# A change to a kernel

A Trainium2 kernel in raw Bass. Each change is traced through the code before it is run; then its result is given, and at the end why.

## The inputs

From the reference program:

~~~python
D_MODEL = 1024
BATCH = 1
SEQ = 512
DEPTH = 2
DEC_BATCH = 8
DEC_SEQ = 4
PAST_LEN = 4096
PAGE_SIZE = 128
N_MIXERS = 2
N_CONV_LAYERS = (DEPTH + 1) // 2
N_GLA_LAYERS = DEPTH // 2
D_FF = ((8 * D_MODEL // 3 + 255) // 256) * 256
CONV_WIDTH = 31
GLA_HEADS = 4
GLA_DK = D_MODEL // 2 // GLA_HEADS
GLA_DV = D_MODEL // GLA_HEADS
GLA_DKT = GLA_HEADS * GLA_DK
GLA_DVT = GLA_HEADS * GLA_DV
GLA_GATE_RANK = 16
GLA_TAU = 16.0
GLA_CHUNK = 32
EPS = 1e-6
kernel_name = 'macaron_conformer_conv_gla_hybrid_step'
_drawn_inputs = setup_inputs
def setup_inputs(seed: int = 0) -> dict:
    key = jax.random.key(seed)
    ks = iter(jax.random.split(key, 32))
    nrm = lambda shape, scale: jax.random.normal(next(ks), shape, jnp.float32) * scale
    gain = lambda shape: 1.0 + 0.02 * jax.random.normal(next(ks), shape, jnp.float32)
    d_in = 2 * GLA_DKT + 2 * GLA_DVT + GLA_GATE_RANK
    return {
        'x_prompt': nrm((BATCH, SEQ, D_MODEL), 1.0),
        'x_sample': nrm((DEC_BATCH, DEC_SEQ, D_MODEL), 1.0),
        'state_conv': nrm((N_CONV_LAYERS, DEC_BATCH, CONV_WIDTH - 1, D_MODEL), 0.5),
        'state_gla': nrm((N_GLA_LAYERS, DEC_BATCH, GLA_HEADS, GLA_DK, GLA_DV), 1.0),
        'norm_ffn_pre': gain((DEPTH, D_MODEL)),
        'norm_mix': gain((DEPTH, D_MODEL)),
        'norm_ffn_post': gain((DEPTH, D_MODEL)),
        'norm_final': gain((D_MODEL,)),
        'ffn_w_gate': nrm((DEPTH, 2, D_MODEL, D_FF), D_MODEL ** -0.5),
        'ffn_w_up': nrm((DEPTH, 2, D_MODEL, D_FF), D_MODEL ** -0.5),
        'ffn_w_down': nrm((DEPTH, 2, D_FF, D_MODEL), D_FF ** -0.5),
        'conv_w_pw1': nrm((N_CONV_LAYERS, D_MODEL, 2 * D_MODEL), D_MODEL ** -0.5),
        'conv_b_pw1': nrm((N_CONV_LAYERS, 2 * D_MODEL), 0.02),
        'conv_w_dw': nrm((N_CONV_LAYERS, CONV_WIDTH, D_MODEL), CONV_WIDTH ** -0.5),
        'conv_b_dw': nrm((N_CONV_LAYERS, D_MODEL), 0.02),
        'conv_ln_g': gain((N_CONV_LAYERS, D_MODEL)),
        'conv_ln_b': nrm((N_CONV_LAYERS, D_MODEL), 0.02),
        'conv_w_pw2': nrm((N_CONV_LAYERS, D_MODEL, D_MODEL), D_MODEL ** -0.5),
        'conv_b_pw2': nrm((N_CONV_LAYERS, D_MODEL), 0.02),
        'gla_w_in': nrm((N_GLA_LAYERS, D_MODEL, d_in), D_MODEL ** -0.5),
        'gla_w_gate2': nrm((N_GLA_LAYERS, GLA_GATE_RANK, GLA_DKT), GLA_GATE_RANK ** -0.5),
        'gla_b_gate': nrm((N_GLA_LAYERS, GLA_DKT), 0.1),
        'gla_onorm_g': gain((N_GLA_LAYERS, GLA_DV)),
        'gla_w_out': nrm((N_GLA_LAYERS, GLA_DVT, D_MODEL), GLA_DVT ** -0.5),
    }
def setup_inputs(seed=0):
    import zlib
    import numpy as np
    out = dict(_drawn_inputs(seed))
    spreads = {}
    factors = {'norm_ffn_pre': 3.729,
     'norm_ffn_post': 5.102,
     'norm_final': 8.195,
     'conv_ln_g': 10.227,
     'conv_ln_b': 10.649,
     'gla_onorm_g': 55.718,
     'conv_b_pw1': 2.698,
     'conv_b_pw2': 7.193}
    for name, (base, spread) in spreads.items():
        noise = np.random.default_rng([zlib.crc32(name.encode()), seed]).standard_normal(out[name].shape)
        drawn = base * np.exp(spread * noise) if base else spread * noise
        out[name] = __import__('jax').numpy.asarray(drawn.astype(out[name].dtype))
    for name, factor in factors.items():
        out[name] = (out[name] * factor).astype(out[name].dtype)
    return out
~~~

## The kernel

This version passes the check below. Parts that the changes do not touch are left out, as marked.

~~~python
from contextlib import ExitStack
import concourse.bass as bass
from concourse import mybir
ALU = mybir.AluOpType
ACT = mybir.ActivationFunctionType
AX_X = mybir.AxisListType.X
F32 = mybir.dt.float32
F32R = mybir.dt.float32r
I32 = mybir.dt.int32
P = 128
RING = 4
AHEAD = 3
SLOT_K = 8
SLOT_W = 160
LN_EXP = "natural_log_exp_and_others"
def build(nc, x_prompt, x_sample, state_conv, state_gla, norm_ffn_pre, norm_mix, norm_ffn_post, norm_final,
# ... lines 17 to 19 left out
    _, SEQ, D = x_prompt.shape
    NB, DEC, _ = x_sample.shape
    NS = NB * DEC
    T = SEQ + NS
    HALF = T // 2
    M = D // P
    DFF = ffn_w_gate.shape[3]
    F = DFF // P
    TAPS = conv_w_dw.shape[1]
    HIST = TAPS - 1
    _, _, H, DK, DV = state_gla.shape
# ... lines 31 to 34 left out
    TT = SEQ // P
    VB = DV // P
# ... lines 37 to 42 left out
    with ctx:
# ... lines 44 to 55 left out
        XG = taken[0]
        xg_hi = sb("xg_hi", [P, M, T], F32R)
        xg_lo = sb("xg_lo", [P, M, T], F32R)
        HHI = taken[0]
        h_hi = sb("h_hi", [P, F, T], F32R)
        taken[0] += (HHI - taken[0]) % 512
        HLO = taken[0]
# ... lines 63 to 84 left out
        ident = sb("ident", [P, P])
# ... lines 86 to 92 left out
        C_ON = C_BG + H
        NPAR = C_ON + VB
        par = sb("par", [P, NPAR])
        wdw = sb("wdw", [P, TAPS * M])
# ... lines 97 to 103 left out
        BLK = T * 4
        A0, B0 = HHI + M * BLK, HLO + M * BLK
        FC, KH, COMBOS = F // 2, M // 2, 7
        B11, T1, B21, B22, T2, T4, T3 = range(COMBOS)
        PART = KH * HALF * 4
        xc_hi = at("xc_hi", [P, COMBOS, KH, HALF], F32R, XG)
        xc_lo = at("xc_lo", [P, COMBOS - 1, KH, HALF], F32R, A0)
        xc_raw = at("xc_raw", [P, COMBOS - 1, KH, HALF], F32, A0)
        xe_lo = at("xe_lo", [P, COMBOS, KH, HALF], F32R, A0)
        t3_lo = at("t3_lo", [P, KH, HALF], F32R, XG + COMBOS * PART)
        t3_raw = at("t3_raw", [P, KH, HALF], F32, XG + COMBOS * PART)
# ... lines 115 to 131 left out
        W_PLACES = [
            {"A": Place("w0a", 2, o, o + 2 * HS), "U": Place("w0u", 1, o + 4 * HS, None),
             "B": Place("w0b", 1, o + 5 * HS, o + 6 * HS), "C": Place("w0c", 2, o + 7 * HS, o + 9 * HS),
             "D": Place("w0d", 2, o + 11 * HS, o + 13 * HS)},
            {"A": Place("w1a", 2, EXTRA, EXTRA + 2 * HS), "U": Place("w1u", 1, REM, None),
             "B": Place("w1b", 1, EXTRA + 4 * HS, EXTRA + 5 * HS),
             "C": Place("w1c", 2, EXTRA + 6 * HS, EXTRA + 8 * HS),
             "D": Place("w1d", 2, REM + HS, REM + 3 * HS)}]
        ENTRY_PLACE = dict(W_PLACES[1], U=Place("weu", 1, HHI + 5 * BLK, None),
                           D=Place("wed", 2, HLO + 6 * BLK, HHI + 6 * BLK))
        NEXT_PLACE = dict(W_PLACES[0], A=Place("wna", 2, B0, B0 + 2 * HS), U=Place("wnu", 1, HLO + 5 * BLK, None))
        FIRST_PLACE = dict(W_PLACES[1], U=Place("wfu", 1, B0, None), D=Place("wfd", 2, B0 + HS, REM + 3 * HS))
        xin = at("xin", [P, TT + 1, D], F32, HHI)
        pin = at("pin", [P, P], F32, HLO)
        win = at("win", [P, 2, P], F32, HLO + 512)
        xin_sq = at("xin_sq", [P, 2, D], F32, HLO + 2048)
        xin_ss = at("xin_ss", [P, TT + 1], F32, HLO + 2048 + 8192)
        rdiag = at("rdiag", [P, TT + 1, P], F32, HLO + 4096 + 8192)
        xtok = at("xtok", [P, TT + 1, D], F32, XG)
        gain = at("gain", [P, D], F32, XG + 20480)
# ... lines 152 to 156 left out
        tail_out = at("tail_out", [P, D], F32, B0 + M * BLK + 8192)
        prod = at("prod", [P, NS, TAPS], F32, TA)
        hist_in = at("hist_in", [P, 2, 2, P], F32, REM)
        assert NS * TAPS <= 2 * T
# ... lines 161 to 164 left out
        DVE_TAPS = [TAPS - 1 - ACT_TAPS - n for n in PE_TAPS]
# ... lines 166 to 179 left out
        S = at("S", [P, 2, H, DV], F32, o)
# ... lines 181 to 213 left out
        ps = nc.alloc_psum_tensor("ps", [P, 8, BANK], F32)
        def bank_pair(pair):
            return ps[:, 2 * pair:2 * pair + 2, 0:HALF]
        def halves(ap):
            return ap.rearrange("p (c n) -> p c n", c=2)
        def sem(name):
            return ctx.enter_context(nc.semaphore(name))
# ... lines 221 to 227 stand in the diff
        s_xsq = sem("s_xsq")
        s_diag = sem("s_diag")
        s_r0 = sem("s_r0")
        s_par = sem("s_par")
        s_parc = sem("s_parc")
# ... lines 233 to 235 left out
        w_done = sem("w_done")
        u_init = sem("u_init")
# ... lines 238 to 265 left out
        x_split = sem("x_split")
# ... lines 267 to 360 left out
        SPLITS = {0: 0, 1: 1, 4: 2, 5: 3}
        BEGIN = 4
        NATURAL = tuple(range(M))
# ... lines 364 to 368 left out
        def fast_ffn(index, layer, which, q, e, r, order, plain=0):
# ... lines 370 to 392 left out
        f00 = fast_ffn(0, 0, 0, 0, 0, 0, (NATURAL, NATURAL), plain=BEGIN)
# ... lines 394 to 407 left out
        f00.next_sum, f10.next_sum = FastStage(), FastStage()
        f00.next_sum.e, f00.next_sum.squares = 1, 0
# ... lines 410 to 432 left out
        KV_PAIR = (PAIR_B, PAIR_A, PAIR_B, PAIR_A, PAIR_B, PAIR_A, PAIR_B, PAIR_B)
        KV_BEFORE = (None, None, 0, 1, 2, 3, 4, 6)
        def kv_place(s):
            pair = KV_PAIR[s // 4]
# ... lines 437 to 445 left out
        PRODUCTS = ((1, 3, "A", 0, B11), (5, 1, "C", 0, T1), (2, 0, "A", 1, B21), (6, 3, "C", 1, T2),
                    (3, 1, "D", 1, B22), (4, 2, "B", 0, T4), (7, 3, "D", 0, T3))
        LANES, HEAD = ((0, 2, 4, 6), (1, 3, 5)), 6
        gates_in, ups_in, narrow_in = {}, {}, {}
        def pair_at(g):
            if g in (f00.g0, f11.g0):
# ... lines 452 to 470 left out
        for s in (f00, f01, f10, f11):
            if s.plain:
                s0 = s.up.s0
                done = [s0 + 2 * s.plain - RING + (r - s0) % RING + 1 for r in range(RING)]
                last_use.update({(1, name): (w_done, s0 + 1) for name in "AUBC"})
                last_use[1, "D"] = (w_done, s0 + 3)
                last_use.update({(0, "A"): (w_done, s0 + 1 if s is f11 else done[0]), (0, "B"): (w_done, done[1]),
                                 (0, "C"): (w_done, max(done[1:3])), (0, "D"): (w_done, done[2])})
# ... lines 479 to 490 left out
        for name in "AUBCD":
            free_pair[f01.g0 + 1, name] = (w_done, pw2.s0 + (5 if name == "A" else 7))
        uses = {}
        for s in (f00, f01, f10, f11):
# ... lines 495 to 501 left out
        for s, s0 in ((f00, pw1.s0), (f10, gz.s0)):
# ... lines 503 to 510 left out
        for s in (f00, f01, f10, f11):
# ... lines 512 to 525 left out
        def moving(t, k, c):
            if t is xc_hi or t is xe_lo:
                return t[:, ((B11, T3), (B21, B22))[k // KH][c], k % KH, :]
            return t[:, k, c * HALF:(c + 1) * HALF]
# ... lines 530 to 532 left out
        def load_slot(sp, j, i, per, source):
            wait(sp, w_done, j + per * i - RING + 1)
            nk = source.shape[0] // P
            sp.dma_start(w_raw[j % RING][:, 0:nk, 0:P], source.rearrange("(k p) m -> p k m", p=P)).then_inc(
                w_loaded[j % RING], 16)
        def load_pair(sp, s, c, j):
# ... lines 539 to 546 left out
            if g == f00.g0 + FC - BEGIN + 1:
# ... lines 548 to 554 left out
            for name, rows in (("U", up[0:KH * P, col:col + P]), ("B", up[KH * P:, col:col + P])):
                sp.dma_start(place[name].raw[:, :, :], rows.rearrange("(k p) m -> p k m", p=P)
                             ).then_inc(p_up_in[b], 16)
        def load_fast(sp, s):
# ... lines 559 to 565 stand in the diff
                        load_pair(sp, s, 0, s.plain)
                for j in blocks(s, c):
                    if block_of(s, c, j) not in (f00.g0, f01.g0, f11.g0):
                        load_pair(sp, s, c, j)
                for u in range(M):
                    col = s.order[c][u] * P
                    for piece in range(2):
                        n, nk = narrow(s, c, u, piece), narrow_blocks(piece)
                        row = (FC * c + M * piece) * P
                        sp.wait_ge(*free_narrow[n])
                        sp.dma_start(narrow_place(s, c, u, piece).raw[:, 0:nk, :],
                                     down[row:row + nk * P, col:col + P].rearrange("(k p) m -> p k m", p=P)
                                     ).then_inc(narrow_in[n][0], 16)
        def load_square(sp, s, w, col0=0, blocks=M):
# ... lines 580 to 589 left out
        def low(dve, n, i=0, per=0):
            n, i = (n + per * i, 0) if isinstance(i, int) else (n, i)
            if n >= SLOTS:
                return
            dve.wait_ge(w_high, n + 1 + per * i)
            nc.vector.tensor_tensor(w_lo[n % RING][:, :, 0:P], w_raw[n % RING][:, :, 0:P],
                                    w_hi[n % RING][:, :, 0:P].bitcast(F32), ALU.subtract).then_inc(w_split, 1)
        def slot_products(pe, n, pair, a_hi, a_lo, nk=SLOT_K, k0=0, kt=SLOT_K, i=0, per=0, ready=None, halfway=None):
            pe.wait_ge(w_split, n + 1 + per * i)
            r = n % RING
            for k in range(nk):
                if ready is not None:
                    pe.wait_ge(ready[0], ready[1] + k + 1)
                if halfway is not None and k == nk // 2:
                    halfway()
# ... lines 605 to 614 stand in the diff
                    for c in range(2):
                        last = nc.tensor.matmul(
                            ps[:, 2 * pairs[j] + c, 0:HALF], w[(n + j) % RING][:, k, 0:P], moving(a, k, c),
                            start=(k == 0 and w is w_hi and a is a_hi), stop=(k == SLOT_K - 1 and a is a_lo))
                return last
            for k in range(SLOT_K):
                pe.wait_ge(*((ready[0], ready[1] + k + 1) if high_ready is None else
                             (high_ready[0], high_ready[1] + k + 1)))
                for j in range(len(pairs)):
                    if k == 0:
                        pe.wait_ge(w_split, n + j + 1)
                    products(k, j, ((w_hi, a_hi), (w_lo, a_hi)))
                    if between is None:
                        if high_ready is not None:
                            pe.wait_ge(ready[0], ready[1] + k + 1)
                        last = products(k, j, ((w_hi, a_lo),))
                        if k == SLOT_K - 1:
                            last.then_inc(w_done, 1)
                if between is not None:
                    between(k)
                    pe.wait_ge(ready[0], ready[1] + k + 1)
                    for j in range(len(pairs)):
                        last = products(k, j, ((w_hi, a_lo),))
                        if k == SLOT_K - 1:
                            last.then_inc(w_done, 1)
        def pe_stat(pe, e, pair):
            pe.wait_ge(s_acc, e)
            for c in range(2):
                last = nc.tensor.matmul(ps[:, 2 * pair + c, 0:HALF], ones[:, :], acc[:, c * HALF:(c + 1) * HALF],
# ... lines 644 to 647 left out
        def hist_bank(m):
            c, u = HIST_UNIT[m]
            return 2 * down_pair(f00, c, u + 1)
        def history_transposes(pe, m):
            n = NB // 2 * HIST
            pe.wait_ge(c_hist[m % 2], 32 * (m // 2 + 1))
            for b in range(2):
                last = nc.tensor.transpose(ps[:, hist_bank(m), b * n:(b + 1) * n],
                                           hist_in[0:n, m % 2, b, :], ident[0:n, 0:n])
            last.then_inc(c_tr, 1)
# ... lines 658 to 671 stand in the diff
                for t in range(TT):
                    nc.tensor.matmul(ps[:, bank, t * P:(t + 1) * P], ones[:, :], rdiag[:, t, :], start=True, stop=True)
                nc.tensor.matmul(ps[:, bank + 1, 0:NS], ones[:, :], rdiag[:, TT, 0:NS], start=True, stop=True).then_inc(
                    s_stat, 1)
            else:
                pe.wait_ge(evac, u0)
                pe_stat(pe, s.e, s.pairs[3])
            slot_products(pe, s0 + 2, s.pairs[2], xc_hi, xe_lo)
            if s is f00:
# ... lines 681 to 683 left out
            slot_products(pe, s0 + 3, s.pairs[3], xc_hi, xe_lo)
            for n in range(4, 2 * s.plain):
                pe.wait_ge(evac, u0 + s.pairs[0:4].index(s.pairs[n]) + 1)
                slot_products(pe, s0 + n, s.pairs[n], xc_hi, xe_lo)
        def pe_square(pe, s, a_hi, a_lo, ready, high_ready):
            wide_products(pe, s.s0, [(s.u0 + j) % 4 for j in range(2)], a_hi, a_lo, ready, high_ready)
            for j in range(2, M):
                pe.wait_ge(evac, s.u0 + j - 3)
                slot_products(pe, s.s0 + j, (s.u0 + j) % 4, a_hi, a_lo)
        def gain_col(q):
            return (q % 3 * 2 + q // 3) * M
        def act_entry_high(act, q, m):
            nc.scalar.activation(entry_rows(xc_hi, m), halves(x[:, m, :]), ACT.Copy,
                                 scale=par[:, gain_col(q) + m:gain_col(q) + m + 1]).then_inc(x_high, 1)
        def dve_entry_split(dve, q, m):
            dve.wait_ge(x_high, M * SPLITS[q] + m + 1)
            nc.vector.scalar_tensor_tensor(
                out=entry_rows(xe_lo, m), in0=halves(x[:, m, :]), scalar=par[:, gain_col(q) + m:gain_col(q) + m + 1],
                in1=entry_rows(xc_hi, m).bitcast(F32), op0=ALU.mult, op1=ALU.subtract).then_inc(x_split, 1)
        def act_x_high(act, unit, q, m):
            act.wait_ge(evac, unit + 1)
            if q < 6:
                nc.scalar.activation(xg_hi[:, m, :], x[:, m, :], ACT.Copy,
                                     scale=par[:, bass.ds(gain_col(q) + m, 1)]).then_inc(x_high, 1)
        def dve_x_split(dve, q, m):
            if q < 6:
                dve.wait_ge(x_high, M * SPLITS[q] + m + 1)
                nc.vector.scalar_tensor_tensor(
                    out=xg_lo[:, m, :], in0=x[:, m, :], scalar=par[:, bass.ds(gain_col(q) + m, 1)],
                    in1=xg_hi[:, m, :].bitcast(F32), op0=ALU.mult, op1=ALU.subtract).then_inc(x_split, 1)
        def pe_fast(pe, s):
            def one(g, which, k, t):
# ... lines 716 to 718 left out
                lo = t3_lo if combo == T3 else (xe_lo if s.plain else xc_lo)[:, combo]
                w = place.lo if t == 2 else place.hi
                a = lo[:, k, :] if t == 1 else xc_hi[:, combo, k, :]
                last = nc.tensor.matmul(ps[:, bank, 0:HALF], w[:, KH * half + k, :], a,
# ... lines 723 to 727 left out
            def product(g, which, ks, ready=None):
                for k in ks:
                    if ready is not None:
                        pe.wait_ge(xc_low, ready[k])
# ... lines 732 to 755 left out
            for c in range(2):
# ... lines 757 to 759 left out
                for j in blocks(s, c):
# ... lines 761 to 767 left out
                    else:
                        pe.wait_ge(evac, s.first.u0 + 6 + 2 * j)
                        if s is f00:
                            pe.wait_ge(c_tre, 6)
                    if c == 0 and j == 0:
                        for which in (0, 1):
                            inputs(g, which)
                            product(g, which, every, ready=early)
                        for which in (2, 3, 4, 5):
                            inputs(g, which)
                            product(g, which, every[:-1], ready=late)
                        pe.wait_ge(evac, u0)
                        pe_stat(pe, s.e, 2)
                        for which in (2, 3, 4, 5):
                            product(g, which, every[-1:], ready=late)
# ... lines 783 to 801 left out
                for u in range(M):
                    pair = down_pair(s, c, u)
# ... lines 804 to 824 left out
        def act_pair_high(act, g, name):
# ... lines 826 to 832 left out
            else:
                act.wait_ge(p_sum, 4 * g + 4)
                if g == f01.g0:
                    act.wait_ge(w_done, gz.s0)
            nc.scalar.activation(place.hi[:, :, :], place.raw[:, :, :], ACT.Copy).then_inc(p_high, 1)
        def act_narrow_high(act, s, c, u, piece):
            n, place, nk = narrow(s, c, u, piece), narrow_place(s, c, u, piece), narrow_blocks(piece)
            act.wait_ge(*narrow_in[n])
            nc.scalar.activation(place.hi[:, 0:nk, :], place.raw[:, 0:nk, :], ACT.Copy).then_inc(d_high, 1)
        def act_entry_scale(act, q, i):
            nc.scalar.activation(xc_raw[:, T1, i, :], x[:, i, 0:HALF], ACT.Copy,
                                 scale=par[:, gain_col(q) + i:gain_col(q) + i + 1])
            nc.scalar.activation(t3_raw[:, i, :], x[:, KH + i, HALF:T], ACT.Copy,
                                 scale=par[:, gain_col(q) + KH + i:gain_col(q) + KH + i + 1]).then_inc(xc_scaled, 1)
        def act_entry_combo_high(act, q, i):
            act.wait_ge(xc_sum, sums_at[q, i])
            nc.scalar.activation(xc_hi[:, T1, i, :], xc_raw[:, T1, i, :], ACT.Copy)
            nc.scalar.activation(xc_hi[:, T2:T4 + 1, i, :], xc_raw[:, T2:T4 + 1, i, :], ACT.Copy).then_inc(xc_high, 1)
        def act_combo_scale(act, q, i, late, ready):
            act.wait_ge(*ready)
            if late:
                nc.scalar.activation(xc_raw[:, B21:B22 + 1, i, :], halves(x[:, KH + i, :]), ACT.Copy,
                                     scale=par[:, gain_col(q) + KH + i:gain_col(q) + KH + i + 1]).then_inc(xc_scaled, 1)
            else:
                nc.scalar.activation(xc_raw[:, B11, i, :], x[:, i, 0:HALF], ACT.Copy,
                                     scale=par[:, gain_col(q) + i:gain_col(q) + i + 1]).then_inc(xc_scaled, 1)
# ... lines 859 to 865 left out
        def act_combo_high(act, q, i, late):
            act.wait_ge(xc_sum, sums_at[q, i, late])
            if late:
                nc.scalar.activation(xc_hi[:, B21:T3, i, :], xc_raw[:, B21:T3, i, :], ACT.Copy)
                nc.scalar.activation(xc_hi[:, T3, i, :], t3_raw[:, i, :], ACT.Copy).then_inc(xc_high, 1)
            else:
                nc.scalar.activation(xc_hi[:, B11:B21, i, :], xc_raw[:, B11:B21, i, :], ACT.Copy).then_inc(xc_high, 1)
        def first_snapshot(act, s):
# ... lines 874 to 876 left out
            nc.scalar.activation(ta[:, g % 2, 0:HALF], ps[:, 3 + 4 * group(s, 0, 0), 0:HALF], ACT.Copy).then_inc(p_snap, 1)
# ... lines 878 to 882 left out
        def act_fast(act, s):
# ... lines 884 to 894 left out
            def plain_blocks():
# ... lines 896 to 919 left out
                act.wait_ge(w_done, s0 + 2 * s.plain)
                nc.scalar.activation(xc_hi[:, T3, :, :], t3_raw[:, :, :], ACT.Copy).then_inc(xc_high, 1)
# ... lines 922 to 1000 left out
        def dve_pair_sums(dve, g, steps):
# ... lines 1002 to 1005 left out
            for step in steps:
# ... lines 1007 to 1014 left out
                elif step == 1:
                    dve.wait_ge(p_gate_in[b], 16 * (g // 2 + 1))
                    if g != f01.g0:
                        dve.wait_ge(*free_pair[g, "D"])
# ... lines 1019 to 1031 left out
        def dve_narrow_low(dve, s, c, u, piece):
            n, place, nk = narrow(s, c, u, piece), narrow_place(s, c, u, piece), narrow_blocks(piece)
# ... lines 1034 to 1057 left out
        def dve_entry_combo_low(dve, q, i):
# ... lines 1059 to 1061 left out
            nc.vector.tensor_tensor(xe_lo[:, T2:T4 + 1, i, :], xc_raw[:, T2:T4 + 1, i, :],
                                    xc_hi[:, T2:T4 + 1, i, :].bitcast(F32), ALU.subtract).then_inc(xc_low, 1)
# ... lines 1064 to 1081 left out
        def dve_combo_low(dve, q, i, late):
# ... lines 1083 to 1088 left out
            else:
                nc.vector.tensor_tensor(xc_lo[:, B11:B21, i, :], xc_raw[:, B11:B21, i, :],
                                        xc_hi[:, B11:B21, i, :].bitcast(F32), ALU.subtract).then_inc(xc_low, 1)
        def dve_fast(dve, s):
# ... lines 1093 to 1112 left out
            def plain_blocks():
# ... lines 1114 to 1125 left out
                if s is f00:
# ... lines 1127 to 1129 left out
                    nc.vector.tensor_scalar(rB[:, SEQ:T], ps[:, bank + 1, 0:NS], float(D), None, ALU.mult).then_inc(
# ... lines 1131 to 1134 left out
                for j in range(s.plain):
                    p = j % 2
                    dve.wait_ge(w_done, s0 + 2 * j + 1)
# ... lines 1138 to 1145 left out
                    dve.wait_ge(w_done, s0 + 2 * j + 2)
# ... lines 1147 to 1159 left out
            for c in range(2):
# ... lines 1161 to 1201 left out
                for u in range(M):
# ... lines 1203 to 1225 left out
                    if s is f00 and (c, u) in HIST_AT:
                        dve_history(dve, HIST_AT[c, u])
                    if c == 1 and s is not f11:
# ... lines 1229 to 1232 left out
                        else:
                            dve_x_split(dve, s.q + 1, m)
                            dve_add_square(dve, s.next_sum, u)
                            if u >= M - AHEAD:
                                low(dve, s.next_slot + u - M + AHEAD)
        pool_steps = [0]
        def pool_square_sum(pool, src, e, ready, order=NATURAL):
            for m in order:
                pool.wait_ge(*ready(order.index(m)))
# ... lines 1242 to 1256 left out
        def dve_rsqrt(dve, r, pair, stat, n=T, sums=None, terms=1, c0=0, meanwhile=None):
            cols = slice(c0, c0 + n)
            if pair is None:
                dve.wait_ge(*stat)
                nc.vector.tensor_scalar(nv[:, cols], sums, 1.0 / terms, EPS, ALU.mult, ALU.add).then_inc(s_nv, 1)
            else:
                dve_rsqrt_begin(dve, pair, stat)
# ... lines 1264 to 1266 left out
        def dve_rsqrt_begin(dve, pair, stat):
            dve.wait_ge(*stat)
            nc.vector.tensor_scalar(halves(nv[:, :]), bank_pair(pair), EPS, None, ALU.add).then_inc(s_nv, 1)
# ... lines 1270 to 1279 left out
        def act_seed(act, r, n=T, load=True, c0=0):
            cols = slice(c0, c0 + n)
            if load:
                act.preload_act_table_set(LN_EXP)
            act.wait_ge(s_nv, 3 * r + 1)
            nc.scalar.activation(ns[:, cols], nv[:, cols], ACT.Ln).then_inc(s_seed, 1)
            act.wait_ge(s_seed, 2 * r + 1)
            nc.scalar.activation(rB[:, cols], ns[:, cols], ACT.Exp, scale=-0.5).then_inc(s_seed, 1)
# ... lines 1288 to 1300 left out
        def dve_history(dve, m):
            dve.wait_ge(c_tre, m + 1)
            for t in range(DEC):
                last = nc.vector.tensor_tensor(
                    prod[:, :, :].rearrange("p (b t) j -> p b t j", t=DEC)[:, :, t, :], hist[:, :, t:t + TAPS],
                    wdw[:, :].rearrange("p (j m) -> p j m", m=M)[:, :, m].rearrange(
                        "p (o j) -> p o j", o=1).to_broadcast([P, NB, TAPS]), ALU.mult)
# ... lines 1308 to 1311 left out
            nc.vector.tensor_scalar(hs[:, m, :], hs[:, m, :], par[:, C_BDW + m:C_BDW + m + 1], None,
# ... lines 1313 to 1320 left out
            if tiles[-1] == TT:
                nc.vector.tensor_tensor(xtok[0:NS, TT, cols], row_tile(m, TT), gain[0:NS, cols],
                                        ALU.mult).then_inc(f_g, 1)
        PAR_ROWS = [(q * 2 * M, v.rearrange("l d -> (l d)")) for q, v in enumerate((norm_ffn_pre, norm_mix,
# ... lines 1325 to 1330 stand in the diff
                    loaded, 16)
        def load_taps(queue, b, loaded):
            n = TAPS * M // 2
            taps = conv_w_dw[0].rearrange("j (m p) -> (j m) p", p=P)
            queue.dma_start(win[0:n, b, :], taps[b * n:(b + 1) * n, :]).then_inc(loaded, 16)
# ... lines 1336 to 1340 left out
        def tap(j, m):
            return wdw[:, j * M + m:j * M + m + 1]
        def squares(b):
            return (ta if b % 4 < 2 else tb)[:, b % 2, :]
# ... lines 1345 to 1354 stand in the diff
                    if j < RING:
                        sp.wait_ge(d_done, ring_free[pw1.s0 + j])
                    col = (0 if j % 2 else D) + j // 2 * P
                    load_slot(sp, pw1.s0 + j, 0, 0, conv_w_pw1[0, :, col:col + P])
# ... lines 1359 to 1389 left out
            for m in range(M):
                if m == 4:
                    sp.wait_ge(w_done, gkq.s0 + 2 * H)
# ... lines 1393 to 1407 left out
        def _(pool):
            nc.gpsimd.memset(ident[:, :], 0.0).then_inc(s_const, 1)
            nc.gpsimd.memset(ones[:, :], 1.0 / D).then_inc(s_const, 1)
            nc.gpsimd.memset(xin_ss[:, :], 0.0).then_inc(s_const, 1)
            pool.wait_ge(s_const, 3)
            nc.gpsimd.affine_select(out=ident[:, :], in_=ident[:, :], compare_op=ALU.not_equal, fill=1.0, base=0,
                                    pattern=[[-1, P]], channel_multiplier=1).then_inc(s_const, 1)
# ... lines 1415 to 1421 stand in the diff
                        "c (r q m) -> c r q m", q=SHIFTS, m=M)[:, :, q, :]
                    pool.dma_start(w_shift[q * GROUP:(q + 1) * GROUP, g, :, :], taps_of_shift).then_inc(c_wshift, 16)
            pool.wait_ge(p_done, 7 * (FC - 1 - BEGIN) + DONE_POS["U"])
            for m in range(M):
# ... lines 1426 to 1433 left out
            pool.wait_ge(d_done, f00.n0 + 4 * M)
# ... lines 1435 to 1490 left out
            pool.wait_ge(p_done, 7 * (block_of(f11, 1, FC - 1) + 1))
            pool.dma_start(gain[:, :], norm_final.rearrange("(o d) -> o d", o=1).to_broadcast([P, D])).then_inc(
                f_gain, 16)
            nc.gpsimd.memset(xtok_ss[:, :, :], 0.0).then_inc(f_const, 1)
# ... lines 1495 to 1528 stand in the diff
                pe.wait_ge(c_ushift[m % 3], 16 * SHIFTS * SHIFTS * (m // 3 + 1))
                wait(pe, c_fin, m - 1)
                for n in range(ROUNDS_OF[m]):
                    for g in range(SHIFTS):
# ... lines 1533 to 1537 left out
            def moment(m, pair, src, done, terms=M):
                for c in range(2):
                    last = nc.tensor.matmul(ps[:, 2 * pair + c, 0:HALF], ones[:, :], src[:, c * HALF:(c + 1) * HALF],
# ... lines 1541 to 1548 left out
            for j in range(2):
                pe.wait_ge(evac, u0 + j - 3)
                slot_products(pe, s0 + j, j, xg_hi, xg_lo, ready=(x_split, M * SPLITS[1]) if j == 0 else None)
                if j == 0:
                    pe_stat(pe, 1, 3)
            for m in range(1, M):
                for g in range(2):
                    j = 2 * m + g
                    pe.wait_ge(evac, u0 + j - 1)
                    slot_products(pe, s0 + j, g, xg_hi, xg_lo)
# ... lines 1559 to 1571 left out
            for m in range(M):
                last = nc.tensor.transpose(ps[0:HIST + NS, 2 + m // 4, (m % 4) * P:(m % 4 + 1) * P],
                                           uext[:, m, SEQ:UEXT], ident[:, :])
# ... lines 1575 to 1580 left out
            filler_products(6, x[:, 0, 0:SEQ], 7)
# ... lines 1582 to 1587 left out
            slot_products(pe, gz.s0, gpair(gz.u0), xg_hi, xg_lo, ready=(x_split, M * SPLITS[4]))
            pe.wait_ge(evac, GN)
            pe_stat(pe, 4, AUX1)
            def transposes(k, src):
                wait(pe, g_tre, 2 * k)
                for t in range(TT):
                    nc.tensor.transpose(ps[:, 2 * AUX0, t * P:(t + 1) * P], src[:, t * P:(t + 1) * P], ident[:, :])
                nc.tensor.transpose(ps[0:NS, 2 * AUX0 + 1, 0:P], src[:, SEQ:T], ident[:, :]).then_inc(g_tr, 1)
            for j in range(M):
                pe.wait_ge(evac, gv.u0 + j - 1)
                slot_products(pe, gv.s0 + j, gpair(gv.u0 + j), xg_hi, xg_lo)
# ... lines 1599 to 1604 left out
            def gates(h):
                pair = (AUX1, AUX0)[h % 2]
                wait(pe, g_min, h - 1)
                for c in range(2):
                    last = nc.tensor.matmul(ps[:, 2 * pair + c, 0:HALF], wg2[96:128, h * DK:(h + 1) * DK],
                                            zr[96:128, c * HALF:(c + 1) * HALF], start=True, stop=True)
                last.then_inc(g_mm, 1)
            for j in range(M):
                pe.wait_ge(evac, gr.u0 + j - 1)
                slot_products(pe, gr.s0 + j, gpair(gr.u0 + j), xg_hi, xg_lo, halfway=last_transposes if j == 0 else None)
# ... lines 1615 to 1622 left out
            def kq_unit(j, halfway=None):
# ... lines 1624 to 1627 left out
                slot_products(pe, gkq.s0 + j, kq_pair(j), xg_hi, xg_lo, halfway=halfway)
# ... lines 1629 to 1678 left out
            def sample_keys(h):
                pe.wait_ge(g_tre, 2 * M + 2 * h + 1)
                nc.tensor.transpose(ps[0:NS, T_BANK, 0:P], k32[:, h % 2, SEQ:T], ident[:, :]).then_inc(g_tr, 1)
# ... lines 1682 to 1706 left out
            def rows_to_columns(b):
# ... lines 1708 to 1713 left out
                for t in range(TT):
                    last = nc.tensor.transpose(ps[:, 2 * rows_pair(b), t * P:(t + 1) * P],
                                               v_tok[:, t, b * P:(b + 1) * P], ident[:, :])
                last.then_inc(g_ot, 1)
                pe.wait_ge(g_ons, b // VB + 1)
                nc.tensor.transpose(ps[:, 2 * rows_pair(b) + 1, 0:P], o_s[:, b * P:(b + 1) * P],
                                    ident[:, :]).then_inc(g_ots, 1)
# ... lines 1721 to 1731 left out
            filler_products(2 * gwo_pair(0), x[:, 0, 0:SEQ], 1)
            rows_to_columns(0)
            rows_to_columns(1)
            filler_products(2 * gwo_pair(0), x[:, 0, 0:SEQ], 1)
            pe.wait_ge(g_tre, 2 * M + 2 * H)
            pe.wait_ge(g_S, TT * H)
            wide_products(pe, gwo.s0, [gwo_pair(0), gwo_pair(1)], h_hi, h_lo, (h_split, gla_h0), (h_high, gla_h0),
                          between=lambda k: rows_to_columns(k + 2) if k + 2 < 2 * H else None)
            for j in range(2, M):
# ... lines 1741 to 1745 left out
                slot_products(pe, gwo.s0 + j, gwo_pair(j), h_hi, h_lo,
# ... lines 1747 to 1751 left out
            def to_rows(m, tiles):
                for t in tiles:
                    last = nc.tensor.transpose(row_tile(m, t), x[:, m, t * P:min((t + 1) * P, T)], ident[:, :])
# ... lines 1755 to 1760 left out
            for u in range(M - 1):
# ... lines 1762 to 1765 left out
                for piece in range(2):
                    n, place = narrow(f11, 1, u, piece), narrow_place(f11, 1, u, piece)
                    pe.wait_ge(d_low, n + 1)
                    for k in range(narrow_blocks(piece)):
# ... lines 1770 to 1772 left out
                        for w, a in ((place.hi, fast_hi), (place.hi, fast_lo), (place.lo, fast_hi)):
                            for t in range(2):
                                last = nc.tensor.matmul(
                                    ps[:, 2 * down_pair(f11, 1, u) + t, 0:HALF], w[:, k, :],
                                    a[b][:, t * HALF:(t + 1) * HALF],
# ... lines 1778 to 1785 left out
            for t in range(2):
                for b in range(FC):
                    place, k = narrow_place(f11, 1, u, b // M), b % M
                    for w, a in ((place.hi, fast_hi), (place.hi, fast_lo), (place.lo, fast_hi)):
                        last = nc.tensor.matmul(
                            ps[:, 2 * down_pair(f11, 1, u) + t, 0:HALF], w[:, k, :],
                            a[b][:, t * HALF:(t + 1) * HALF], start=(b == 0 and w is place.hi and a is fast_hi),
# ... lines 1793 to 1805 left out
        def _(act):
            load_vectors(act, PAR_ROWS[:4], s_in)
            load_taps(act, 0, s_in)
            act.preload_act_table_set(LN_EXP)
# ... lines 1810 to 1826 stand in the diff
                nc.scalar.activation(x[:, m + 1, 0:SEQ], ps[:, m + 1, :], ACT.Copy).then_inc(s_xo, 1)
                act.wait_ge(evac, m // 2 + 1)
# ... lines 1829 to 1841 stand in the diff
                nc.scalar.activation(rdiag[:, t, :], ident[:, :], ACT.Copy, scale=rB[:, t:t + 1]).then_inc(s_diag, 1)
            act_fast(act, f00)
            act_seed(act, 1)
            act.preload_act_table(ACT.Sigmoid)
            for m in range(M):
                p = m % 2
                act.wait_ge(evac, pw1.u0 + 2 * m + 1)
                nc.scalar.activation(tb[:, p, :], tb[:, p, :], ACT.Sigmoid,
                                     bias=par[:, C_BPW1 + M + m:C_BPW1 + M + m + 1]).then_inc(a_done, 1)
# ... lines 1851 to 1857 left out
                nc.scalar.activation(cv[:, m, 0:SEQ], uext[:, m, 0:SEQ], ACT.Identity,
                                     bias=par[:, C_BDW + m:C_BDW + m + 1], scale=tap(0, m)).then_inc(c_tap0, 1)
# ... lines 1860 to 1881 left out
            act_seed(act, 2, load=False)
            act.preload_act_table(ACT.Silu)
            for m in range(M):
                act.wait_ge(c_norm, m + 1)
                nc.scalar.activation(ta[:, m % 2, :], ta[:, m % 2, :], ACT.Silu, bias=par[:, C_LNB + m:C_LNB + m + 1],
                                     scale=par[:, C_LNG + m:C_LNG + m + 1]).then_inc(a_done, 1)
# ... lines 1888 to 1901 left out
            act_seed(act, 5)
# ... lines 1903 to 1915 left out
            for h in range(H):
                act.wait_ge(g_mm, h + 1)
                nc.scalar.activation(halves(bc[:, h, :]), bank_pair((AUX1, AUX0)[h % 2]), ACT.Abs,
                                     bias=par[:, C_BG + h:C_BG + h + 1]).then_inc(g_abs, 1)
# ... lines 1920 to 1980 left out
            act_seed(act, 6, TT * H + 2, load=False)
# ... lines 1982 to 2003 left out
            act_seed(act, 7, 2, load=False, c0=TT * H + 2)
# ... lines 2005 to 2041 left out
            act_seed(act, R_FINAL, len(FIRST), load=False)
# ... lines 2043 to 2046 left out
            act_seed(act, R_FINAL + 1, len(REST), load=False, c0=REST[0])
# ... lines 2048 to 2053 left out
        def _(dve):
            dve.wait_ge(s_xs, 1)
            nc.vector.tensor_copy(x[:, :, SEQ:T], ps[:, 0, 0:M * NS].rearrange("p (m n) -> p m n", m=M)).then_inc(
                s_xse, 1)
            def block_in(m):
# ... lines 2059 to 2076 stand in the diff
            dve.wait_ge(c_zero, 1)
            dve.wait_ge(c_hs, 3 * M)
            nc.vector.tensor_reduce(same[:, :], ident[:, :].rearrange("p (q c) -> p c q", q=SHIFTS), AX_X,
                                    ALU.add).then_inc(c_same, 1)
# ... lines 2081 to 2113 left out
            for m in range(M):
                p = m % 2
                n = pw1.s0 + 2 * m
                dve.wait_ge(w_done, n + 1)
                nc.vector.tensor_tensor(halves(tb[:, p, :]), bank_pair(0), halves(rB[:, :]), ALU.mult).then_inc(evac, 1)
                dve.wait_ge(w_done, n + 2)
# ... lines 2120 to 2122 left out
                bias = par[:, C_BPW1 + m:C_BPW1 + m + 1]
# ... lines 2124 to 2129 left out
                for d in range(DEC):
# ... lines 2131 to 2134 left out
                    if d < 2 and m < M - 1:
                        low(dve, n + d + AHEAD)
# ... lines 2137 to 2139 left out
            low(dve, pw2.s0 + 1)
# ... lines 2141 to 2144 left out
            low(dve, pw2.s0 + 2)
# ... lines 2146 to 2155 left out
            for u, m in enumerate(PAIRED):
                dve.wait_ge(w_done, pw2.s0 + u + 1)
                nc.vector.scalar_tensor_tensor(
                    out=halves(x[:, m, :]), in0=bank_pair((pw2.u0 + u) % 4), scalar=par[:, C_BPW2 + m:C_BPW2 + m + 1],
                    in1=halves(x[:, m, :]), op0=ALU.add, op1=ALU.add).then_inc(evac, 1)
                if u + AHEAD < M:
                    low(dve, pw2.s0 + u + AHEAD)
# ... lines 2163 to 2176 left out
            dve.wait_ge(w_done, gz.s0 + 1)
            nc.vector.tensor_tensor(halves(zr[:, :]), bank_pair(gpair(gz.u0)), halves(rB[:, :]),
                                    ALU.mult).then_inc(evac, 1)
            low(dve, gz.s0 + AHEAD)
            for j in range(M):
                dve.wait_ge(w_done, gv.s0 + j + 1)
# ... lines 2183 to 2185 left out
                low(dve, gv.s0 + j + AHEAD)
            def r_unit(j):
                dve.wait_ge(w_done, gr.s0 + j + 1)
# ... lines 2189 to 2194 left out
            for h in range(H):
# ... lines 2196 to 2198 left out
                nc.vector.tensor_scalar(halves(la[:, h, :]), bank_pair((AUX1, AUX0)[h % 2]),
                                        par[:, C_BG + h:C_BG + h + 1], 0.0, ALU.add, ALU.min).then_inc(g_min, 1)
# ... lines 2201 to 2290 left out
            for h in range(H + 1):
                if h < H:
# ... lines 2293 to 2298 left out
                    dve.wait_ge(w_done, gkq.s0 + 2 * h + 1)
# ... lines 2300 to 2306 left out
                if h < H:
                    key_steps(h)
                    low(dve, gkq.s0 + 2 * h + AHEAD)
                    dve.wait_ge(w_done, gkq.s0 + 2 * h + 2)
# ... lines 2311 to 2364 left out
            for j in range(M):
# ... lines 2366 to 2368 left out
                dve.wait_ge(w_done, gwo.s0 + j + 1)
# ... lines 2370 to 2381 left out
            def last_half(c, semaphore):
                cols = slice(c * HALF, (c + 1) * HALF)
                dve.wait_ge(f_mm, c + 1)
                nc.vector.tensor_tensor(ns[:, cols], ps[:, bank + c, 0:HALF], rB[:, cols], ALU.mult).then_inc(d_scaled, 1)
# ... lines 2386 to 2426 left out
~~~

## The check

Each version is built for the chip and then run in the instruction-level simulator with its race detector on. The run must end, and the outputs must be finite and agree with the reference within bounds. A version can fail by a data race, a semaphore race, a deadlock, NaN or inf, wrong values, a read of memory that it has not written, or a refusal by the build. The simulator fills memory that was never written with NaN and refuses most reads of bytes that still belong to an earlier tile.

## Change 1, to the kernel above

~~~diff
--- before.py
+++ after.py
@@ -221,7 +221,10 @@
         s_const = sem("s_const")
         s_in = sem("s_in")
         s_inp = sem("s_inp")
-        s_x = [sem(f"s_x{t}") for t in range(TT + 1)]
+        s_x_sample = sem("s_x_sample")
+        s_x_first = [sem(f"s_x_first{i}") for i in range(TT // 2)]
+        s_x_late = sem("s_x_late")
+        s_gain = sem("s_gain")
         s_xs = sem("s_xs")
         s_xse = sem("s_xse")
         s_xo = sem("s_xo")
@@ -559,7 +562,13 @@
             gate, up, down = (w[s.layer, s.which] for w in (ffn_w_gate, ffn_w_up, ffn_w_down))
             for c in range(2):
                 for n in range(0 if c else 2 * s.plain):
+                    if s is f00 and n == 1:
+                        for t in range(TT):
+                            sp.dma_start(xin[:, t, XHALF:D], x_prompt[0, t * P:(t + 1) * P, XHALF:D]
+                                         ).then_inc(s_x_late, 16)
                     if s is f00 and n == 2:
+                        sp.wait_ge(s_gain, 1)
+                        load_vectors(sp, PAR_ROWS[8:], s_in)
                         sp.wait_ge(s_par, 1)
                     load_slot(sp, s.up.s0 + n, 0, 0, (gate, up)[n % 2][:, n // 2 * P:(n // 2 + 1) * P])
                     if n == RING:
@@ -605,10 +614,11 @@
                 for w, a in ((w_hi, a_hi), (w_hi, a_lo), (w_lo, a_hi)):
                     for c in range(2):
                         last = nc.tensor.matmul(
-                            ps[:, 2 * pair + c, 0:HALF], w[r][:, k, 0:P], moving(a, k0 + k, c),
+                            ps[:, 2 * pair + c, 0:HALF], w[r][:, k if nk == SLOT_K else k0 + k, 0:P], moving(a, k0 + k, c),
                             start=(k0 + k == 0 and w is w_hi and a is a_hi),
                             stop=(k0 + k == kt - 1 and w is w_lo))
-            last.then_inc(w_done, 1)
+            if nk == SLOT_K or k0 + nk == kt:
+                last.then_inc(w_done, 1)
         def wide_products(pe, n, pairs, a_hi, a_lo, ready, high_ready=None, between=None):
             def products(k, j, parts):
                 for w, a in parts:
@@ -658,14 +668,38 @@
         def filler_products(bank, moving, n):
             for _ in range(n):
                 nc.tensor.matmul(ps[:, bank, :], ones[:, :], moving, start=True, stop=True)
+        def input_block(m, t):
+            return nc.tensor.transpose(ps[:, m, t * P:(t + 1) * P], xin[:, t, m * P:(m + 1) * P], ident[:, :])
+        def late_input(pe):
+            pe.wait_ge(s_parc, 1)
+            pe.wait_ge(s_x_late, 16 * TT)
+            for m in range(M // 2, M):
+                if m == 6:
+                    pe.wait_ge(s_in, 16 * (len(PAR_ROWS) - 4 + 1))
+                    pe.wait_ge(s_inp, 16 * (4 + 1))
+                    nc.tensor.transpose(ps[:, 6, 0:NPAR], pin[0:NPAR, :], ident[0:NPAR, 0:NPAR])
+                    for b in range(2):
+                        n = TAPS * M // 2
+                        last = nc.tensor.transpose(ps[:, 7, b * n:(b + 1) * n], win[0:n, b, :], ident[0:n, 0:n])
+                    last.then_inc(s_par, 1)
+                    pe.wait_ge(s_parc, 3)
+                for t in range(TT):
+                    last = input_block(m, t)
+                last.then_inc(u_init, 1)
         def pe_plain(pe, s):
             u0, s0 = s.up.u0, s.up.s0
             if s is f00:
                 pe.wait_ge(evac, 2)
                 pe.wait_ge(s_xo, 2)
+                for k0 in (0, SLOT_K // 2):
+                    for j in range(2):
+                        slot_products(pe, s0 + j, s.pairs[j], xc_hi, xe_lo, nk=SLOT_K // 2, k0=k0,
+                                      ready=(x_split, M * SPLITS[s.q] + k0))
+                        if j == 0 and k0 == 0:
+                            late_input(pe)
             else:
                 pe.wait_ge(evac, u0 - 2)
-            wide_products(pe, s0, s.pairs[0:2], xc_hi, xe_lo, (x_split, M * SPLITS[s.q]))
+                wide_products(pe, s0, s.pairs[0:2], xc_hi, xe_lo, (x_split, M * SPLITS[s.q]))
             if s is f00:
                 pe.wait_ge(s_diag, TT + 1)
                 bank = 2 * s.pairs[3]
@@ -1325,6 +1359,7 @@
                                                                                     norm_ffn_post))] + [
             (C_BPW1, conv_b_pw1[0]), (C_BDW, conv_b_dw[0]), (C_LNG, conv_ln_g[0]), (C_LNB, conv_ln_b[0]),
             (C_BPW2, conv_b_pw2[0]), (C_BG, gla_b_gate[0]), (C_ON, gla_onorm_g[0])]
+        XHALF, GAIN_COLS = D // 2, 3 * 2 * M
         def load_vectors(queue, rows, loaded):
             for row, v in rows:
                 queue.dma_start(pin[row:row + v.shape[0] // P, :], v.rearrange("(m p) -> m p", p=P)).then_inc(
@@ -1345,10 +1380,9 @@
         block = ctx.enter_context(nc.Block())
         @block.sync
         def _(sp):
-            sp.dma_start(xin[0:NS, TT, :], x_sample.rearrange("b t d -> (b t) d")).then_inc(s_x[TT], 16)
+            sp.dma_start(xin[0:NS, TT, :], x_sample.rearrange("b t d -> (b t) d")).then_inc(s_x_sample, 16)
             for t in range(TT):
-                sp.dma_start(xin[:, t, :], x_prompt[0, t * P:(t + 1) * P, :]).then_inc(s_x[t], 16)
-            load_vectors(sp, PAR_ROWS[8:], s_in)
+                sp.dma_start(xin[:, t, 0:XHALF], x_prompt[0, t * P:(t + 1) * P, 0:XHALF]).then_inc(s_x_first[t // 2], 16)
             load_fast(sp, f00)
             def load_projection(j):
                 if j < 2 * M:
@@ -1415,7 +1449,7 @@
             load_taps(pool, 1, s_inp)
             load_vectors(pool, PAR_ROWS[4:8], s_inp)
             nc.gpsimd.memset(hist[:, :, :], 0.0).then_inc(c_histz, 1)
-            pool.wait_ge(s_parc, 2)
+            pool.wait_ge(s_parc, 3)
             for q in range(SHIFTS):
                 for g in range(SHIFTS):
                     taps_of_shift = wdw[g * GROUP:(g + 1) * GROUP, M:(1 + SHIFTS * MAX_ROUNDS) * M].rearrange(
@@ -1495,34 +1529,23 @@
         @block.tensor
         def _(pe):
             pe.wait_ge(s_const, 4)
-            pe.wait_ge(s_x[TT], 16)
+            pe.wait_ge(s_x_sample, 16)
             for m in range(M):
                 last = nc.tensor.transpose(ps[:, 0, m * NS:(m + 1) * NS], xin[0:NS, TT, m * P:(m + 1) * P],
                                            ident[0:NS, 0:NS])
             last.then_inc(s_xs, 1)
             pe.wait_ge(s_xse, 1)
-            def input_block(m, t):
-                pe.wait_ge(s_x[t], 16)
-                return nc.tensor.transpose(ps[:, m, t * P:(t + 1) * P], xin[:, t, m * P:(m + 1) * P], ident[:, :])
-            for t in range(TT - 1):
-                for m in range(6):
-                    input_block(m, t)
-            pe.wait_ge(s_in, 16 * (len(PAR_ROWS) - 4 + 1))
-            pe.wait_ge(s_inp, 16 * (4 + 1))
-            nc.tensor.transpose(ps[:, 6, 0:NPAR], pin[0:NPAR, :], ident[0:NPAR, 0:NPAR])
-            for b in range(2):
-                n = TAPS * M // 2
-                last = nc.tensor.transpose(ps[:, 7, b * n:(b + 1) * n], win[0:n, b, :], ident[0:n, 0:n])
-            last.then_inc(s_par, 1)
-            for m in range(6):
-                input_block(m, TT - 1).then_inc(u_init, 1)
-            pe.wait_ge(s_parc, 2)
-            for m in range(6, M):
-                for t in range(TT):
+            pe.wait_ge(s_in, 16 * 5)
+            nc.tensor.transpose(ps[:, 4, 0:GAIN_COLS], pin[0:GAIN_COLS, :],
+                                ident[0:GAIN_COLS, 0:GAIN_COLS]).then_inc(s_gain, 1)
+            for t in range(TT):
+                pe.wait_ge(s_x_first[t // 2], 32)
+                for m in range(M // 2):
                     last = input_block(m, t)
-                last.then_inc(u_init, 1)
+                    if t == TT - 1:
+                        last.then_inc(u_init, 1)
             pe.wait_ge(evac, 1)
-            filler_products(0, xin[:, 0, 0:SEQ], 3)
+            filler_products(0, xin[:, 0, 0:SEQ], 2)
             pe_fast(pe, f00)
             def taps(m):
                 pe.wait_ge(c_w, m + 1)
@@ -1810,17 +1833,18 @@
             act.wait_ge(s_const, 4)
             def input_squares(i, t):
                 rows = P if t < TT else NS
-                act.wait_ge(s_x[t], 16)
+                if t == TT:
+                    act.wait_ge(s_x_sample, 16)
+                else:
+                    act.wait_ge(s_x_first[t // 2], 32)
+                    act.wait_ge(s_x_late, 16 * TT)
                 wait(act, s_xsq, i - 1)
                 nc.scalar.activation(xin_sq[0:rows, i % 2, :], xin[0:rows, t, :], ACT.Square,
                                      accum_out=xin_ss[0:rows, t:t + 1]).then_inc(s_xsq, 1)
             input_squares(0, TT)
-            for t in range(TT):
-                input_squares(t + 1, t)
-            act.wait_ge(s_par, 1)
-            nc.scalar.activation(par[:, :], ps[:, 6, 0:NPAR], ACT.Copy).then_inc(s_parc, 1)
-            nc.scalar.activation(wdw[:, :], ps[:, 7, 0:TAPS * M], ACT.Copy).then_inc(s_parc, 1)
-            act.wait_ge(s_parc, 2)
+            act.wait_ge(s_gain, 1)
+            nc.scalar.activation(par[:, 0:GAIN_COLS], ps[:, 4, 0:GAIN_COLS], ACT.Copy).then_inc(s_parc, 1)
+            act.wait_ge(s_parc, 1)
             act.wait_ge(s_xse, 1)
             def block_in(m):
                 act.wait_ge(u_init, m + 2)
@@ -1829,13 +1853,20 @@
                 act_entry_high(act, 0, m)
                 act.wait_ge(s_xo, m // 2 + 1)
                 act_entry_high(act, 0, m + 1)
+            block_in(0)
             high(act, 0)
-            block_in(0)
+            block_in(2)
             high(act, 1)
-            block_in(2)
-            act_seed(act, 0, TT + 1, load=False)
+            for t in range(TT // 2):
+                input_squares(t + 1, t)
+            act.wait_ge(s_par, 1)
+            nc.scalar.activation(par[:, GAIN_COLS:NPAR], ps[:, 6, GAIN_COLS:NPAR], ACT.Copy).then_inc(s_parc, 1)
+            nc.scalar.activation(wdw[:, :], ps[:, 7, 0:TAPS * M], ACT.Copy).then_inc(s_parc, 1)
             block_in(4)
             block_in(6)
+            for t in range(TT // 2, TT):
+                input_squares(t + 1, t)
+            act_seed(act, 0, TT + 1, load=False)
             high(act, 2)
             act.wait_ge(s_rb, 1)
             for t in range(TT + 1):
@@ -2059,18 +2090,20 @@
                 dve.wait_ge(u_init, m + 1)
                 nc.vector.tensor_copy(x[:, m, 0:SEQ], ps[:, m, :]).then_inc(evac, 1)
             block_in(0)
+            dve_entry_split(dve, 0, 0)
+            block_in(2)
+            dve_entry_split(dve, 0, 1)
             low(dve, 0)
-            block_in(2)
-            dve_entry_split(dve, 0, 0)
-            low(dve, 1)
-            dve_entry_split(dve, 0, 1)
-            block_in(4)
             dve_entry_split(dve, 0, 2)
             dve_entry_split(dve, 0, 3)
+            low(dve, 1)
+            block_in(4)
+            for m in range(4, 6):
+                dve_entry_split(dve, 0, m)
+            block_in(6)
+            for m in range(6, M):
+                dve_entry_split(dve, 0, m)
             dve_rsqrt(dve, 0, None, (s_xsq, TT + 1), TT + 1, xin_ss[:, :], D)
-            block_in(6)
-            for m in range(4, M):
-                dve_entry_split(dve, 0, m)
             low(dve, 2)
             dve_fast(dve, f00)
             dve_rsqrt(dve, 1, 3, (s_stat, 2))
~~~

### Trace

1. Hunks in order.
- Semaphores: the `s_x[t]` array becomes `s_x_sample`, `s_x_first[0..1]`, `s_x_late` and `s_gain`.
- `load_fast`: late column halves of `xin` go before slot 1. Before slot 2 come a wait on `s_gain` and `PAR_ROWS[8:]`.
- `slot_products`: weight index is `k0 + k` for partial calls, and `w_done` rises only at the last part.
- `late_input` and `input_block`: banks 4 to 7, `s_par`, `s_parc`, `u_init`.
- `pe_plain` for f00: four half-slot calls replace `wide_products`.
- `XHALF` = 512, `GAIN_COLS` = 48.
- Pool waits `s_parc` 3.
- PE prologue: gain transpose into bank 4, blocks 0 to 3.
- Act: gain copy first, squares split 2 + 2, and `act_seed(0)` moved last.
- DVE: all entry splits now stand before `dve_rsqrt(0)`.

2. Semaphore counts. `PAR_ROWS` has 3 + 7 = 10 entries. Act loads `[:4]` and one tap half into `s_in`: 80, which is the `16 * 5` of the gain wait. SP adds `[8:]`, 2 DMAs, only after `s_gain`, so nothing else can fill the 80. The later wait is 16 * 7 = 112 = 80 + 32. `s_inp` waits for 5 DMAs: 80. `s_x_first` takes two DMAs each and is awaited at 32; `s_x_late` takes four and is awaited at 64. Each wait is for the full sum.

3. Gain path. `pin[0:48, :]` holds the three norm vectors of 16 rows each, loaded before `s_in` 80. The transpose fills `ps[:, 4, 0:48]`, and Act copies it to `par[:, 0:48]`. `gain_col(0) + m` is 0 to 7, inside that range. Before bank 4 is rewritten, `late_input` waits `s_parc` 1. Rows still being loaded into `pin` lie on other partitions.

4. Can the new order deadlock?
- PE: blocks 0 to 3 give `u_init` 4, with no wait on the late halves.
- DVE: `block_in(0)` gives evac 1; split 0 waits `x_high` 1; `block_in(2)` gives evac 2.
- Act: `block_in(0)` needs `u_init` 2 and evac 1; `high(0)`; `block_in(2)` needs evac 2; `high(1)`.
- DVE then does `low(0)` and splits 2 and 3, reaching `x_split` 4.
- PE runs slot 0, k 0..3, then `late_input`: blocks 4 and 5 (`u_init` 6), then parameters and `s_par`.
- SP reaches slot 2 through `s_gain`, loads two vectors, then waits `s_par`.
- Act, after squares 0 and 1, sees `s_par` and raises `s_parc` to 3. PE finishes blocks 6 and 7 (`u_init` 8).
- Act `block_in(4)` needs `u_init` 6 and evac 3; DVE gives evac 3 after `low(1)`. The last trip, `block_in(6)`, needs `u_init` 8 and evac 4.
- Act then squares tiles 2 and 3; DVE waits `s_xsq` 5, and the seed follows `s_nv`.
No cycle is found.

5. Accumulation. Slot 0 with k0=0 starts only at its first high-high product; k0=4 has `start` false and continues in the same banks. The transposes between them use banks 4 to 7. The waits on evac 2 and `s_xo` 2 fit pairs 0 and 1 in banks 0 to 3. The skill's PSUM page limits a start's clearing to its own bank, so the partial sums survive. `w_done` rises at k0=4: once for slot 0, then once for slot 1. The filler moves `xin[:, 0, 0:512]`, exactly the first half, into bank 0 after evac 1. Whether a hidden call passes a partial `nk` is not printed.

6. Which bytes alias `xin`? It occupies HHI to HHI+20480; tile t starts at 4096*t. BLK is 544*4 = 2176 and A0 is HHI+17408, so early `xe_lo` writes touch only sample tile 4. Its square and PE transposes precede `x_high` 1: Act runs the square earlier on its strict FIFO, and waits `s_xse`. Closed.

7. Other alias: `ENTRY_PLACE` puts U at `HHI + 5 * BLK` = HHI+10880. One raw half block is 4*128*4 = 2048 bytes, so it ends at 12928. This overlaps tile 2 (8192..12288) and the start of tile 3 (12288..16384). What frees it? `last_use.update({(1, name): (w_done, s0 + 1) for name in "AUBC"})`, with D at `s0 + 3`. The D entry fits `ENTRY_PLACE`, whose D at HLO+13056 overlaps `rdiag` (HLO+12288..14848), read before slot 2's products. SP calls `load_pair(sp, s, 0, s.plain)` at n == RING, after a slot wait of `w_done` 1. The selection in `pair_at` and part of `load_pair` are left out, but these constants fit the entry buffer being loaded there.

8. Did `w_done` 1 cover the squares before? Yes: slot 0 needed `x_split` 8; splits 4 to 7 stood after `dve_rsqrt(..., (s_xsq, TT + 1), ...)`, which needed all five squares. Act had also issued all of them before any `x_high`.

9. Does it now? `w_done` 1 needs `x_split` 8, hence `x_high` 8 from Act `block_in(6)`. Only after that does Act issue `for t in range(TT // 2, TT): input_squares(t + 1, t)`, reading `xin[:, 2, :]` and `xin[:, 3, :]`. DVE's splits 4 to 7 come before the `s_xsq` wait. PE needs neither `s_diag` nor `s_xsq` before finishing slot 0; `s_diag` is awaited after both first slots. SP's intermediate waits, `s_gain` and `s_par`, precede those squares too. The U DMA into HHI+10880 and Act's reads of tiles 2 and 3 therefore have no printed order. A bad schedule also corrupts the sum of squares.

10. Remaining overlaps. PE reads of `xin` end at `u_init` 8, before `x_split` 8, so they stay ordered. DVE's and Act's later writes into `h_hi` follow the squares through `s_xsq`, Act's by way of its wait on `s_nv`. Pool's move to `s_parc` 3 matches one gain copy plus two.

11. Weighing. Counts, flags and progress hold. The moved squares lost the order that `w_done` 1 carried for the U buffer over `xin`. The expected first failure is a race between the weight DMA and Act's square of tile 2 or 3. The doubt is a hidden wait or a different place for the first pair.

Verdict before the run: it fails with a data race (chance of passing: 17 in 100).

### Result

The version failed with a data race.

~~~text
RaceCondition: Single-core race (core 0)
WRITE(weu_raw_114) without proper synchronization with prior op READ(xin_126) which is Activation instruction #26, but this WRITE is only synchronized with Activation instructions through #25. The current op is SDMA packets on HWDGE queue of SP (qSPDynamicHW) engines 0,1,2,3,4,5,6,7,8,9,10,11,12,13,14,15 (#17 on engine 0).
Prior Instruction I-18220 : ACT Activation wait:S[s_xsq]>=2 out=[dt.float32@xin_sq_129_set+1024:[[2048, 128], [1, 1024]], dt.float32@xin_ss_130_set+2:[[5, 128], [1, 1]]] in=[dt.float32@xin_126_set+2048:[[5120, 128], [1, 1024]], 0, 1, 0] func=ActivationFunctionType.Square  update:S[s_xsq]++1
Current Instruction I-203 :  SP DMACopy wait:S[w_done]>=1 out=[dt.float32@weu_raw_114_set:[[512, 128], [128, 4], [1, 128]]] in=[dt.float32@in_ffn_w_up_set+512:[[2816, 128], [360448, 4], [1, 128]]] queue=qSPDynamicHW mode=Copy oob_is_err=True cce_op=AluOpType.bypass single_packet=False ant_dge_precooked=True  update:S[p_up_in1]+=16
~~~

## Trying a fix

Steps 7 and 9 found it: `weu_raw` is `ENTRY_PLACE`'s U, and Activation #26 squares tile 2 (`xin_126_set+2048`, `xin_ss` column 2), beyond the #25 that `w_done` 1 covers. SP must await all five squares before loading the pair; this keeps Act's new order.

~~~diff
--- before.py
+++ after.py
@@ -573,4 +573,6 @@
                     load_slot(sp, s.up.s0 + n, 0, 0, (gate, up)[n % 2][:, n // 2 * P:(n // 2 + 1) * P])
                     if n == RING:
+                        if s is f00:
+                            sp.wait_ge(s_xsq, TT + 1)
                         load_pair(sp, s, 0, s.plain)
                 for j in blocks(s, c):
~~~

Five squares raise `s_xsq` to exactly 5, so the wait orders the U load after the reads of tiles 2 and 3. The squares need only loads that SP issued before slot 1 and parameters issued before slot 2, so no cycle should arise. The remaining risk is a second fault behind the first, such as a left-out caller with a partial `nk` or another buffer's reuse. That risk is modest. Chance of passing: 85 in 100.

The patched version passed the check.

The run confirms that the added wait orders the U load after Act's reads; the patched version was not run on a chip. "SP must await all five squares" is one cure of several: issuing the late squares before `block_in(6)` would likely serve too. The wait cures the fault with no surplus count, as U also overlaps tile 3, whose square is the fifth. It gives up any overlap of f00's first pair load with those squares. The word "only" in the try's "The squares need only loads that SP issued before slot 1 and parameters issued before slot 2" is too strong: `high(0)` and `high(1)` stand before the late squares on Act and need the weights of slots 0 and 1. SP issues those two loads before the new wait as well, so no cycle follows from them.

## Why change 1 failed

A buffer may be overwritten only when the write is ordered after the last read of its old bytes. That rule is the message's, which asks for the write to be synchronized with the prior read. Before the change, two orders each gave this: Act issued every square before its first `x_high`, and DVE waited for `s_xsq` at `TT + 1` ahead of splits 4 to 7. The change took away both, by moving the last two squares behind `block_in(6)` on Act and splits 4 to 7 ahead of `dve_rsqrt(0)` on DVE.

The Trainium skill's architecture page calls unsynced concurrent access to the same memory a real hazard, so a chip could square weight bytes and get a wrong norm sum (not run).

The trace in hindsight. The forecast before the change was run was right. Steps 7, 8 and 9 decided it and hold. Step 7 rested on left-out lines of `pair_at` and `load_pair`; the message settles that doubt, since it names the raw U buffer and its wait. Step 10 leaned partly on unprinted writes into `h_hi`, and the patched version's pass shows no fault there. The square of tile 3 was likely unordered too, though the message names only tile 2; the patched version's wait covers both.

To carry over. When reads of an input buffer are moved later on one engine, list every buffer that aliases those bytes and check that the semaphore value freeing each still implies the moved reads, including an order that came through another engine's wait.
